# A change to a kernel

A Trainium2 kernel in raw Bass. Each change is traced through the code before it is run; then its result is given, and at the end why.

## The inputs

From the reference program:

~~~python
D_MODEL = 1024
BATCH = 1
SEQ = 512
DEPTH = 2
EPS = 1e-6
BLOCK = 128
MLA_HEADS = 8
MLA_Q_LORA = 256
MLA_KV_LORA = 128
MLA_NOPE = 64
MLA_ROPE = 32
MLA_V = 64
ROPE_BASE = 10000.0
DIL_HEADS = 8
DIL_HEAD_DIM = 64
DIL_PATTERNS = ((128, 1), (512, 4), (2048, 16))
SWA_Q_HEADS = 16
SWA_KV_HEADS = 2
SWA_HEAD_DIM = 64
SWA_WINDOW = 128
D_FF = -(-8 * D_MODEL // (3 * 256)) * 256
N_EVEN = (DEPTH + 1) // 2
N_ODD = DEPTH // 2
MIX_IN_A = MLA_Q_LORA + MLA_KV_LORA + MLA_ROPE
MIX_IN_B = 3 * DIL_HEADS * DIL_HEAD_DIM
MIX_IN = MIX_IN_A + MIX_IN_B
MIX_OUT = MLA_HEADS * MLA_V + DIL_HEADS * DIL_HEAD_DIM
MLA_QK = MLA_NOPE + MLA_ROPE
SWA_QKV = (SWA_Q_HEADS + 2 * SWA_KV_HEADS) * SWA_HEAD_DIM
SWA_OUT = SWA_Q_HEADS * SWA_HEAD_DIM
N_A = DEPTH // 2
N_B = DEPTH - N_A
GLA_HEADS = 4
GLA_DK = (D_MODEL // 2) // GLA_HEADS
GLA_DV = D_MODEL // GLA_HEADS
GLA_GATE_RANK = 16
GLA_TAU = 16.0
GLA_CHUNK = 64
GLA_SPLITS = list(np.cumsum(GLA_COLS)[:-1].tolist())
DIFF_HEADS = 8
def setup_inputs(seed=0):
    out = dict(first_inputs(seed))
    for name, value in second_inputs(seed + 1).items():
        if name != "x":
            out[name + "_2"] = value
    return out
def setup_inputs(seed=0):
    import zlib
    import numpy as np
    out = dict(_drawn_inputs(seed))
    spreads = {}
    factors = {'e_q_norm': 5.362,
     'e_kv_norm': 3.152,
     'a_head_norm_2': 5.027,
     'kv_norm_2': 6.968,
     'k_norm_2': 8.0,
     'b_norm_2': 8.0,
     'b_q_norm_2': 8.0,
     'b_head_norm_2': 7.574}
    for name, (base, spread) in spreads.items():
        noise = np.random.default_rng([zlib.crc32(name.encode()), seed]).standard_normal(out[name].shape)
        drawn = base * np.exp(spread * noise) if base else spread * noise
        out[name] = __import__('jax').numpy.asarray(drawn.astype(out[name].dtype))
    for name, factor in factors.items():
        out[name] = (out[name] * factor).astype(out[name].dtype)
    return out
~~~

## The kernel

This version passes the check below. Parts that the changes do not touch are left out, as marked.

~~~python
from contextlib import ExitStack
import numpy as np
import concourse.bass as bass
from concourse import mybir
F32 = mybir.dt.float32
F32R = mybir.dt.float32r
U32 = mybir.dt.uint32
ACT = mybir.ActivationFunctionType
ALU = mybir.AluOpType
P = 128
TOK = 512
TB = TOK // P
D = 1024
KD = D // P
# ... lines 15 to 38 left out
        self.base, self.entries, self.count = base, entries, len(entries)
def same(base, array, elems, n, first=0):
# ... lines 41 to 51 left out
        self.sem, self.base = sem, base
def wait_for(eng, mark, value):
    if isinstance(mark, Mark):
        eng.wait_ge(mark.sem, value + mark.base)
    else:
        eng.wait_ge(mark, value)
def wait_past(eng, mark, value):
    if value > 0:
        wait_for(eng, mark, value)
# ... lines 61 to 66 left out
def _build(nc, dram, ctx):
# ... lines 68 to 75 left out
    W = dram
    st_ein = stage(same, W["w_e_in"], KD * 256, 2)
    st_dilv = stage(same, W["w_e_v"], KD * 256, 2)
# ... lines 79 to 96 left out
    for layer in range(2):
        if layer == 1:
            st_dv = stage(same, W["w_b_v"], KD * 256, 4)
# ... lines 100 to 110 left out
    xh = sb("xh", [P, KD, TOK], F32R)
    xl = sb("xl", [P, KD, TOK], F32R)
# ... lines 113 to 134 left out
    (d_v,), arena_heads = area("dilv", [("v", (P, 4, TOK), F32)], arena_rest)
    (e_cqh, e_cql, e_ckh, e_ckl, e_q0, e_q1, e_k0, e_k1, e_v0, e_v1, e_p, e_t0, e_causal, e_ropeq), _ = area("mla", [
# ... lines 137 to 140 left out
         ("v0", (P, TB, P), F32), ("v1", (P, TB, P), F32),
# ... lines 142 to 157 left out
    (g_b, g_q0, g_q1, g_k0, g_k1, g_v0, g_v1, g_g0, g_g1, g_tmp0, g_tmp1, g_e0, g_e1,
     g_ks0, g_ks1, g_qs0, g_qs1, g_at, g_masks, g_cum0, g_cum1, g_r1, g_hroot), _ = area("gla", [
         ("b", (P, 4, TOK), F32),
         ("q0", (P, TOK), F32), ("q1", (P, TOK), F32), ("k0", (P, TOK), F32), ("k1", (P, TOK), F32),
         ("v0", (P, TB, 256), F32), ("v1", (P, TB, 256), F32),
# ... lines 163 to 170 left out
    (f_kh, f_kl, f_vo, f_q0, f_q1, f_k0, f_k1, f_v, f_p, f_pt, f_causal), _ = area("diff", [
# ... lines 172 to 180 left out
    ps = ctx.enter_context(nc.psum_tensor("ps", [P, 8, TOK], F32))
# ... lines 182 to 192 left out
    w_used = sem("w_used")
# ... lines 194 to 208 left out
    def mm3(pe, out, sh, sl, mh, ml, start, stop):
        pe.matmul(out, sh, mh, start=start, stop=False)
        pe.matmul(out, sh, ml, start=False, stop=False)
        return pe.matmul(out, sl, mh, start=False, stop=stop)
    def chunk_w(c, kt, cols):
        n, slot = kt * cols, c % NS
        return (wh[slot][:, 0:n].rearrange("p (k n) -> p k n", k=kt),
                wl[slot][:, 0:n].rearrange("p (k n) -> p k n", k=kt))
    CHUNKS = [entry for st in ORDER for entry in st.entries]
    prepared = {"act": 0, "dve": 0}
    def round_weights(act, upto):
        for c in range(prepared["act"], min(upto + 1, len(CHUNKS))):
            elems, slot = CHUNKS[c][1], c % NS
            act.wait_ge(w_loaded[slot], 16 * (c // NS + 1))
            act.activation(wh[slot][:, 0:elems], raw[slot][:, 0:elems], ACT.Copy).then_inc(w_rounded, 1)
            prepared["act"] = c + 1
# ... lines 225 to 232 left out
    def round_first(act, half):
        if half == 0:
            act.wait_ge(w_first, 16)
            act.activation(wh[0][:, 0:HALF], raw[0][:, 0:HALF], ACT.Copy).then_inc(w_half_rounded, 1)
        else:
            act.wait_ge(w_loaded[0], 16)
            act.activation(wh[0][:, HALF:SLOT], raw[0][:, HALF:SLOT], ACT.Copy).then_inc(w_rounded, 1)
# ... lines 240 to 268 left out
    def norm_act(act, N, ready):
# ... lines 270 to 280 left out
        for hi, _, _ in N.outs:
            for t in range(N.nt):
                m += 1
                wait_for(act, s["scaled"], m)
                act.activation(hi[:, t, :], xf[:, (m - 1) % 2, :], ACT.Copy).then_inc(s["rounded"].sem, 1)
# ... lines 286 to 303 left out
                              ALU.subtract).then_inc(s["split"].sem, 1)
# ... lines 305 to 310 left out
    class Fold:
        def __init__(self, after, hi, lo, weight, inner=None, more=False, turn=False):
# ... lines 313 to 321 left out
            self.turned = (self.s["scaled"], 7 if k == 2 else 4)
# ... lines 323 to 326 left out
    def high(act, F, hi, weight, t):
        act.activation(hi[:, t, :], h[:, t, :], ACT.Copy, scale=weight(t)).then_inc(F.s["rounded"].sem, 1)
# ... lines 329 to 331 left out
           .then_inc(F.s["split"].sem, 1)
# ... lines 333 to 386 left out
    def input_act(act, F):
# ... lines 388 to 395 left out
        round_weights(act, 1)
# ... lines 397 to 406 left out
    def root_pe(pe, F):
        s = F.s
        for j in range(2 if F.inner else 1):
            wait_for(pe, s["summed"], 2 * (KD - 1) if F.inner else KD - 1)
            pe.matmul(ps[:, F.bank + j, :], ones[:, :], sq[:, 2 + j, :], start=True, stop=True)\
              .then_inc(s["totaled"].sem, 1)
# ... lines 413 to 445 left out
        def __init__(self, st, kt, nt, xs, ready, before=0, prev=None, flip=0):
# ... lines 447 to 458 left out
    def resid_tile(pe, R, c, k):
        w_h, w_l = chunk_w(c, R.kt, R.nt * P)
        for j in range(R.nt):
            last = mm3(pe, ps[:, 2 * R.pair(c) + j, :], w_h[:, k, j * P:(j + 1) * P],
                       w_l[:, k, j * P:(j + 1) * P], R.xs[0][:, k, :], R.xs[1][:, k, :],
# ... lines 464 to 477 left out
    def resid_pe(pe, R, done=0, late=0, between={}, second=0):
        def go(n, k):
# ... lines 480 to 487 left out
            if k == R.kt - 1:
                last.then_inc(w_used, 1)
# ... lines 490 to 499 left out
    def resid_act(act, R):
        def one(c, n):
            if R.fold:
                fold_act(act, R.fold, n)
            else:
                act.wait_ge(w_used, c + 1)
            round_weights(act, c + 2)
        each_chunk(R.st, one)
    def resid_dve(dve, R):
        def one(c, n):
            par = R.pair(c)
            dve.wait_ge(w_used, c + 1)
# ... lines 512 to 528 left out
    def up_pe(pe, U):
        def one(c, n):
            w_h, w_l = chunk_w(c, KD, 256)
# ... lines 532 to 534 left out
            for k in range(KD):
                if n == 0:
                    wait_for(pe, U.fold.s["split"], k + 1)
                for j in range(2):
                    last = mm3(pe, ps[:, 2 * par + j, :], w_h[:, k, j * P:(j + 1) * P],
                               w_l[:, k, j * P:(j + 1) * P], xh[:, k, :], xl[:, k, :], k == 0, k == KD - 1)
            last.then_inc(w_used, 1)
            if n == 0 and U.root:
                root_pe(pe, U.fold)
        each_chunk(U.st, one)
    def up_act(act, U):
        s = U.s
        def one(c, n):
# ... lines 548 to 550 left out
            if U.swiglu:
                wait_for(act, s["scaled"], 2 * n + 1)
                act.activation(sq[:, par, :], sq[:, par, :], ACT.Silu).then_inc(s["acted"].sem, 1)
                round_weights(act, c + 2)
                wait_for(act, s["made"], n + 1)
                act.activation(at_tile(hidh, n), sq[:, 2 + par, :], ACT.Copy).then_inc(s["rounded"].sem, 1)
            else:
# ... lines 558 to 561 left out
                for j in range(2):
                    wait_for(act, s["acted"], 2 * n + j + 1)
                    act.activation(at_tile(hidh, 2 * n + j), sq[:, 2 + j, :], ACT.Copy).then_inc(s["rounded"].sem, 1)
                round_weights(act, c + 2)
        each_chunk(U.st, one)
    def up_dve(dve, U):
        s = U.s
        def one(c, n):
            par = U.pair(c)
            dve.wait_ge(w_used, c + 1)
# ... lines 572 to 586 left out
                                  ALU.subtract).then_inc(s["split"].sem, 1)
# ... lines 588 to 596 left out
                                      at_tile(hidh, 2 * n + j).bitcast(F32), ALU.subtract).then_inc(s["split"].sem, 1)
                split_weights(dve, c + 2)
        each_chunk(U.st, one)
    lat = sems("lat", "taken roped")
    lraw = e_t0
    k_rot = e_p[:, :, :].rearrange("p a b -> p (a b)")[:, 0:3 * TOK].rearrange("p (a b) -> p a b", a=3)
    def latents_pe(pe):
        for n in range(2):
            c = st_ein.base + n
            w_h, w_l = chunk_w(c, KD, 256)
            if n == 0:
                pe.wait_ge(w_half_split, 1)
            else:
                pe.wait_ge(w_split, c + 1)
            for k in range(KD):
                if n == 0:
                    wait_for(pe, f_attn0.s["split"], k + 1)
                    if k == KD // 2:
                        pe.wait_ge(w_split, c + 1)
                for bank, col in ((0, 0), (1, P)) if n == 0 else ((2, 0), (3, 64), (4, P)):
                    last = mm3(pe, ps[:, bank, :], w_h[:, k, col:col + P], w_l[:, k, col:col + P],
                               xh[:, k, :], xl[:, k, :], k == 0, k == KD - 1)
# ... lines 619 to 646 stand in the diff
        root_act(act, f_attn0)
        round_weights(act, st_dilv.base + 1)
        act.wait_ge(lat["roped"], 4)
        for kbuf in (e_k0, e_k1):
            for hh in range(2):
                act.activation(kbuf[64:P, hh, :], k_rot[64:P, 2, :], ACT.Copy).then_inc(key_placed, 1)
    def latents_dve(dve):
        wait_for(dve, *f_attn0.root)
        dve.wait_ge(w_used, st_ein.base + 1)
        for t in range(2):
            dve.tensor_tensor(lraw[:, t, :], ps[:, t, :], rstd[:, :], ALU.mult).then_inc(lat["taken"], 1)
        dve.wait_ge(const_loaded, 64)
        turn_dve(dve, f_attn0)
        split_weights(dve, st_dilv.base)
        dve.wait_ge(w_used, st_ein.base + 2)
        dve.tensor_tensor(lraw[:, 2, :], ps[:, 2, :], rstd[:, :], ALU.mult).then_inc(lat["taken"], 1)
        dve.wait_ge(rope_loaded, 32)
        for t, tab in enumerate((kc_tab, ks_tab)):
            dve.tensor_tensor(k_rot[64:P, t, :], ps[64:P, 3 + t, :], tab[64:P, :],
                              ALU.mult).then_inc(lat["roped"], 1)
        dve.wait_ge(lat["roped"], 2)
        dve.tensor_tensor(k_rot[64:P, 2, :], k_rot[64:P, 0, :], k_rot[64:P, 1, :],
                          ALU.add).then_inc(lat["roped"], 1)
        dve.wait_ge(lat["roped"], 3)
        dve.tensor_tensor(k_rot[64:P, 2, :], k_rot[64:P, 2, :], rstd[64:P, :], ALU.mult).then_inc(lat["roped"], 1)
        split_weights(dve, st_dilv.base + 1)
    rope_loaded = sem("rope_loaded")
    key_placed = sem("key_placed")
    att_sems = sems("att", "q_made q_staged k_staged v_staged scored masked exped inverted normed turned pt_copied "
                    "pv_done o_rounded o_taken es tab_loaded0 tab_loaded1")
    def att_counts(kind, pairs):
        two = 2 * pairs if kind == "mla" else pairs
        more = kind in ("dil", "swa")
        return dict(q_made=pairs if kind == "dil" else 0, q_staged=two, k_staged=0 if kind == "swa" else two,
                    v_staged=pairs if kind == "mla" else 0, scored=8 * pairs, masked=8 * pairs,
                    exped=(9 if kind == "swa" else 8) * pairs, inverted=pairs, normed=8 * pairs,
                    turned=8 * pairs, pt_copied=8 * pairs, pv_done=pairs, o_rounded=pairs, o_taken=pairs,
# ... lines 684 to 688 left out
        A = Att()
        A.kind, A.st, A.pairs, A.scale, A.first_out = kind, st, pairs, scale, first_out
        A.q, A.k, A.v, A.p, A.pt, A.tab = q, k, v, p, pt, tab
        A.s = marks(att_sems, att_counts(kind, pairs))
# ... lines 693 to 704 left out
    def heads_q(A, st, hh, i):
        if A.kind == "mla":
            return A.q[st][:, hh, i * P:(i + 1) * P]
        return A.q[st][64 * hh:64 * hh + 64, i * P:(i + 1) * P]
    def heads_k(A, st, hh, i):
        a, b = span(A, i)
        if A.kind == "mla":
            return A.k[st][:, hh, a:b]
        return A.k[st][64 * hh:64 * hh + 64, a:b]
    def table(A, st, hh, i):
        a, b = span(A, i)
        if A.kind == "mla":
# ... lines 717 to 724 left out
    def last_chunk(pairs, R, m):
        if m >= len(pairs):
            return R.st.base + m - len(pairs)
        A, p = pairs[m]
        return A.st.base + (2 * p + 1 if A.kind == "mla" else p)
# ... lines 730 to 734 left out
    def att_pe(pe, pairs, ready, R):
        for sm, v in ready:
            wait_for(pe, sm, v)
        def tile(bank, w_h, w_l, col, x, ks, n=KD):
            for k in ks:
                last = mm3(pe, ps[:, bank, :], w_h[:, k, col:col + P], w_l[:, k, col:col + P],
                           x[0][:, k, :], x[1][:, k, :], k == 0, k == n - 1)
            return last
        def pieces(A, p):
            s = A.s
            if A.kind == "swa":
                c = A.st.base + p
                def query(k):
                    w_h, w_l = chunk_w(c, KD, P)
# ... lines 749 to 751 left out
                    last = tile(A0, w_h, w_l, 0, (xh, xl), (k,))
                    if k == KD - 1:
                        last.then_inc(w_used, 1)
                return [lambda k=k: query(k) for k in range(KD)], (2, 2, 2, 1, 1)
            if A.kind == "dil":
                c = A.st.base + p
                def one(which, k):
                    w_h, w_l = chunk_w(c, KD, 256)
                    if k == 0:
                        if which == 0:
                            pe.wait_ge(w_split, c + 1)
                            if p == 0:
                                wait_for(pe, a_mla.s["v_staged"], 4)
                        wait_since(pe, s["k_staged" if which else "q_staged"], p)
                    last = tile(A0 + which, w_h, w_l, which * P, (xh, xl), (k,))
                    if k == KD - 1:
                        last.then_inc(w_used if which else s["q_made"].sem, 1)
                return [lambda a=a, k=k: one(a, k) for a in range(2) for k in range(KD)], (4, 3, 3, 3, 3)
            c = A.st.base + 2 * p
# ... lines 771 to 778 stand in the diff
                    last = tile(A0 + hh, w_h, w_l, hh * P, (e_cqh, e_cql), range(2), 2)
                last.then_inc(w_used, 1)
            def keys():
                w_h, w_l = chunk_w(c + 1, 1, 256)
                pe.wait_ge(w_split, c + 2)
                for hh in range(2):
                    wait_for(pe, s["q_staged"], 2 * p + hh + 1)
                    tile(A0 + hh, w_h, w_l, hh * P, (e_ckh, e_ckl), range(1), 1)\
                        .then_inc(keys_made, 1)
            def values(half):
                w_h, w_l = chunk_w(c + 1, 1, 256)
                vh = w_h[:, 0, :].rearrange("p (a b) -> p a b", a=2)[:, :, 64:P]
                vl = w_l[:, 0, :].rearrange("p (a b) -> p a b", a=2)[:, :, 64:P]
                if half == 0:
                    wait_for(pe, s["k_staged"], 2 * p + 1)
                for t in (2 * half, 2 * half + 1):
                    last = mm3(pe, ps[:, A0, t * P:(t + 1) * P], e_ckh[:, 0, t * P:(t + 1) * P],
                               e_ckl[:, 0, t * P:(t + 1) * P], vh, vl, True, True)
                if half == 1:
                    last.then_inc(w_used, 1)
            return [queries, keys, lambda: values(0), lambda: values(1)], (1, 1, 1, 0, 1)
        def scores(A, p, ns):
            s, st = A.s, p % 2
            if ns[0] == 0:
# ... lines 803 to 808 stand in the diff
                    wait_since(pe, s["masked"], 8 * (p - 1) + min(n + 3, 8))
                else:
                    wait_since(pe, s["masked"], 8 * p + n - 4 if n > 4 else 8 * (p - 1) + min(n + 6, 8))
                pe.matmul(score_block(A, n), heads_q(A, st, hh, i), heads_k(A, st, hh, i),
                          start=True, stop=True).then_inc(s["scored"].sem, 1)
        def turn(A, p, hh, g, cur=None):
            s = A.s
            if cur and A.kind != "swa":
                wait_for(pe, cur[0].s["masked"], 8 * cur[1] + 5)
            u = 8 * p + 4 * hh + 2 * g
            if A.kind == "swa":
                wait_for(pe, s["normed"], u + 2)
                wait_past(pe, s["pt_copied"], u - 2)
                for i in (2 * g, 2 * g + 1):
# ... lines 823 to 826 left out
                last.then_inc(s["turned"].sem, 2)
                return
            for i in (2 * g, 2 * g + 1):
# ... lines 830 to 834 left out
                last.then_inc(s["turned"].sem, 1)
        def pv(A, p):
# ... lines 837 to 839 left out
            if A.kind == "mla":
                wait_for(pe, s["v_staged"], p + 1)
# ... lines 842 to 904 left out
    def early(m, cur):
        return m >= 2 or cur[0].kind != "mla"
    def att_act(act, pairs, R):
        def load_table(A, p):
            if A.kind == "mla":
                return
            st = p % 2
            if A.kind == "dil" and p == 0:
                act.wait_ge(w_used, st_mla.base + 8)
# ... lines 914 to 917 left out
        def keys(A, p):
            for hh in range(2):
                act.wait_ge(keys_made, 2 * p + hh + 1)
                act.activation(A.k[p % 2][0:64, hh, :], ps[0:64, A0 + hh, :], ACT.Copy)\
                   .then_inc(A.s["k_staged"].sem, 1)
        def values(A, p):
            act.wait_ge(w_used, A.st.base + 2 * p + 2)
            act.activation(A.v[p % 3][:, :, :], ps[:, A0, :].rearrange("p (a b) -> p a b", a=TB),
                           ACT.Copy).then_inc(A.s["v_staged"].sem, 1)
# ... lines 927 to 938 left out
        def copies(A, p, hh, g):
# ... lines 940 to 942 left out
            if A.kind == "swa":
                wait_for(act, s["turned"], u + 2)
                if g == 0:
                    act.activation(pt[:, 0, 0:256], ps[:, T_BANK, 0:256], ACT.Copy).then_inc(s["pt_copied"].sem, 1)
                    act.activation(pt[:, 1, P:256], ps[:, T_BANK, 256 + P:512], ACT.Copy)\
                       .then_inc(s["pt_copied"].sem, 1)
                else:
                    act.activation(pt[:, 0:2, 256:512], ps[:, T_BANK + 1, :].rearrange("p (a b) -> p a b", a=2),
                                   ACT.Copy).then_inc(s["pt_copied"].sem, 2)
                return
            for i in (2 * g, 2 * g + 1):
                wait_for(act, s["turned"], u + i - 2 * g + 1)
                act.activation(pt[:, 0:i + 1, i * P:(i + 1) * P],
                               ps[:, T_BANK + i % 2, 0:(i + 1) * P].rearrange("p (a b) -> p a b", a=i + 1),
                               ACT.Copy).then_inc(s["pt_copied"].sem, 1)
        def output(A, p):
            wait_for(act, A.s["pv_done"], p + 1)
            act.activation(at_tile(oh, A.first_out + p), ps[:, O_BANK, :], ACT.Copy)\
               .then_inc(A.s["o_rounded"].sem, 1)
        def step(m, cur, nx, prev, pp):
            mla_next = nx and nx[0].kind == "mla"
# ... lines 964 to 968 left out
            if early(m, cur):
                round_weights(act, last_chunk(pairs, R, m + 2))
# ... lines 971 to 982 left out
            round_weights(act, last_chunk(pairs, R, m + 2 if nx else m + 3))
# ... lines 984 to 990 left out
        if pairs[0][0].kind == "mla":
            keys(*pairs[0])
            values(*pairs[0])
            round_weights(act, last_chunk(pairs, R, 1))
        att_steps(pairs, step, tail)
    def att_dve(dve, pairs, R):
# ... lines 997 to 999 left out
        def rotate(A, p):
            dve.wait_ge(w_used, A.st.base + 2 * p + 1)
# ... lines 1002 to 1004 left out
        def keys(A, p):
            dve.wait_ge(w_used, A.st.base + p + 1)
            dve.tensor_tensor(A.k[p % 2][:, :], ps[:, A1, :], rstd[:, :], ALU.mult).then_inc(A.s["k_staged"].sem, 1)
        def queries(A, p):
            if A.kind == "swa":
                dve.wait_ge(w_used, A.st.base + p + 1)
# ... lines 1011 to 1013 left out
        def masks(A, p, ns):
            s, st = A.s, p % 2
            if ns[0] == 0:
                if A.kind != "mla":
# ... lines 1018 to 1020 left out
                wait_since(dve, s["turned"], 8 * (p - 1))
            for n in ns:
# ... lines 1023 to 1025 left out
                both = 2 if A.kind == "swa" and i % 2 == 0 else 0
                wait_for(dve, s["scored"], 8 * p + n + both + 1)
# ... lines 1028 to 1054 left out
        def step(m, cur, nx, prev, pp):
# ... lines 1056 to 1064 left out
            if nx_kind == "mla":
# ... lines 1066 to 1081 left out
        A, p = pairs[0]
# ... lines 1083 to 1095 left out
    a_mla = attention("mla", st_mla, 4, 96.0 ** -0.5, (e_q0, e_q1), (e_k0, e_k1),
# ... lines 1097 to 1099 left out
    a_dil = attention("dil", st_dil, 4, 0.125, (d_q0, d_q1), (d_k0, d_k1), d_v,
# ... lines 1101 to 1108 left out
    def swa_kv_pe(pe):
        c = st_okv.base
        w_h, w_l = chunk_w(c, KD, 256)
        pe.wait_ge(w_split, c + 1)
        for k in range(KD):
            wait_for(pe, f_attn1.s["split"], k + 1)
            last = mm3(pe, ps[:, A1, :], w_h[:, k, 0:P], w_l[:, k, 0:P], xh[:, k, :], xl[:, k, :],
                       k == 0, k == KD - 1)
        last.then_inc(kv_keys, 1)
        root_pe(pe, f_attn1)
        for t in range(TB):
            for k in range(KD):
                last = mm3(pe, ps[:, O_BANK, t * P:(t + 1) * P], xh[:, k, t * P:(t + 1) * P],
                           xl[:, k, t * P:(t + 1) * P], w_h[:, k, P:2 * P], w_l[:, k, P:2 * P],
                           k == 0, k == KD - 1)
        last.then_inc(w_used, 1)
    def swa_kv_act(act):
        root_act(act, f_attn1)
        act.wait_ge(w_used, st_okv.base + 1)
        wait_for(act, *f_attn1.turned)
        for t in range(TB):
            act.activation(s_v[:, t, :], ps[:, O_BANK, t * P:(t + 1) * P], ACT.Copy, scale=roots[:, t:t + 1])\
               .then_inc(kv_taken, 1)
        round_weights(act, st_swa.base + 1)
# ... lines 1133 to 1149 left out
    def gla_pieces(pe, hd):
        c = st_gla.base + 4 * hd
        def half(which, n):
            w_h, w_l = chunk_w(c, KD, 256)
# ... lines 1154 to 1157 left out
            for k in range(4 * n, 4 * n + 4):
                last = mm3(pe, ps[:, which, :], w_h[:, k, which * P:(which + 1) * P],
                           w_l[:, k, which * P:(which + 1) * P], xh[:, k, :], xl[:, k, :],
                           k == 0, k == KD - 1)
            if n == 1:
                last.then_inc(w_used if which else G["q_made"], 1)
        def value(t):
            w_h, w_l = chunk_w(c + 1, KD, 256)
# ... lines 1166 to 1170 left out
            for k in range(KD):
                last = mm3(pe, ps[:, t // 2, (t % 2) * 256:(t % 2) * 256 + 256],
                           xh[:, k, t * P:(t + 1) * P], xl[:, k, t * P:(t + 1) * P],
                           w_h[:, k, :], w_l[:, k, :], k == 0, k == KD - 1)
            if t == 1:
                last.then_inc(G["v0_made"], 1)
            elif t == 3:
                last.then_inc(w_used, 1)
        def gate(j, n):
            w_h, w_l = chunk_w(c + 2 + j, KD, P)
# ... lines 1181 to 1183 left out
            for k in range(4 * n, 4 * n + 4):
                last = mm3(pe, ps[:, j, :], w_h[:, k, :], w_l[:, k, :], xh[:, k, :], xl[:, k, :],
                           k == 0, k == KD - 1)
            if n == 1:
                last.then_inc(w_used, 1)
# ... lines 1189 to 1191 left out
    def gla_gate_pe(pe):
        c = st_z.base
        w_h, w_l = chunk_w(c, KD, P)
        pe.wait_ge(w_split, c + 1)
        for k in range(KD):
            wait_for(pe, f_a.s["split"], k + 1)
            last = mm3(pe, ps[:, 3, :], w_h[:, k, :], w_l[:, k, :], xh[:, k, :], xl[:, k, :],
                       k == 0, k == KD - 1)
        last.then_inc(w_used, 1)
        root_pe(pe, f_a)
# ... lines 1202 to 1211 left out
    def gla_gate_act(act):
# ... lines 1213 to 1217 left out
        round_weights(act, st_gla.base + 1)
# ... lines 1219 to 1229 left out
        round_weights(act, st_gla.base + 2)
        gla_values(act, 0, 0)
        round_weights(act, st_gla.base + 3)
        gla_values(act, 0, 1)
        round_weights(act, st_gla.base + 4)
    def gla_gate_dve(dve):
# ... lines 1236 to 1239 left out
        dve.wait_ge(w_used, st_z.base + 1)
# ... lines 1241 to 1262 left out
    def gla_key(dve, hd):
        dve.wait_ge(w_used, st_gla.base + 4 * hd + 1)
# ... lines 1265 to 1267 left out
    def gla_values(act, hd, j):
        if j == 0:
            act.wait_ge(G["v0_made"], hd + 1)
        else:
            act.wait_ge(w_used, st_gla.base + 4 * hd + 2)
        if hd == 0:
            wait_for(act, *f_a.turned)
        wait_past(act, G["out_made"], 4 * (hd - 1))
        for t in (2 * j, 2 * j + 1):
            act.activation(V2[hd % 2][:, t, :], ps[:, j, (t % 2) * 256:(t % 2) * 256 + 256], ACT.Copy,
                           scale=roots[:, t:t + 1]).then_inc(G["v_taken"], 1)
    def gla_gates(dve, hd):
        for j in range(2):
            dve.wait_ge(w_used, st_gla.base + 4 * hd + 3 + j)
# ... lines 1282 to 1370 left out
    def gla_act(act):
# ... lines 1372 to 1382 left out
        def rounded(hd):
            for dv in range(2):
                act.wait_ge(G["hy2"], 2 * hd + dv + 1)
                act.activation(oh[:, 2 * hd + dv, :], g_y[:, dv, :], ACT.Copy).then_inc(G["rounded"], 1)
# ... lines 1387 to 1390 left out
        def step(hd, st, nx, prev):
            for lv, s_ in enumerate(LEVELS):
# ... lines 1393 to 1412 left out
                if lv == 2:
                    round_weights(act, st_gla.base + 4 * hd + 5)
                elif lv == 4:
                    round_weights(act, st_gla.base + 4 * hd + 6)
                elif lv == 6 and nx:
                    round_weights(act, st_gla.base + 4 * hd + 7)
# ... lines 1419 to 1425 left out
            act.activation(g_ktt[:, :], ps[:, 4, :], ACT.Copy).then_inc(G["ktt_taken"], 1)
# ... lines 1427 to 1431 left out
            if nx:
                round_weights(act, st_gla.base + 4 * hd + 8)
# ... lines 1434 to 1529 left out
    F = sems("diff", "v_staged v_placed q_made raw_staged squared sums_made logged rooted q_staged k_staged "
             "scored masked exped inverted p_scaled normed turned pt_copied pv_done o_taken")
# ... lines 1532 to 1537 left out
    def lambda_act(act):
        act.dma_start(f_lam, dram["lambda_rows"]).then_inc(L["loaded"], 16)
        act.dma_start(f_causal[:, :], dram["tab_causal"]).then_inc(L["loaded"], 16)
        root_act(act, f_b)
        for t in range(KD):
            high(act, f_b, f_kh, gain("b"), t)
        act.wait_ge(L["dots"], 2)
        act.activation(lam[:, 2:4], lam[:, 0:2], ACT.Exp).then_inc(L["exped"], 1)
    def lambda_dve(dve):
        root_dve(dve, f_b)
        for t in range(KD):
            wait_for(dve, f_b.s["rounded"], KD + t + 1)
            low(dve, f_b, f_kh, f_kl, gain("b"), t)
        dve.wait_ge(L["loaded"], 32)
        for j in range(2):
            dve.tensor_tensor_reduce(f_q1[:, 64 * j:64 * j + 64], f_lam[:, 128 * j:128 * j + 64],
                                     f_lam[:, 128 * j + 64:128 * j + 128], 1.0, 0.0, ALU.mult, ALU.add,
                                     lam[:, j:j + 1]).then_inc(L["dots"], 1)
        dve.wait_ge(L["exped"], 1)
        dve.tensor_tensor(lam[:, 4:5], lam[:, 3:4], lam[:, 2:3], ALU.subtract).then_inc(L["made"], 1)
        dve.wait_ge(L["made"], 1)
        dve.tensor_scalar(lam[:, 7:8], lam[:, 4:5], -LAMBDA_INIT, None, ALU.add).then_inc(L["made"], 1)
        dve.tensor_scalar(lam[:, 5:6], gains[:, GAINS["b_head"]:GAINS["b_head"] + 1], 1.0 - LAMBDA_INIT,
                          None, ALU.mult).then_inc(L["made"], 1)
        dve.wait_ge(L["made"], 3)
# ... lines 1563 to 1595 stand in the diff
            w_h, w_l = chunk_w(c, KD, 256)
# ... lines 1597 to 1603 stand in the diff
            x = (xh, xl) if which else (f_kh, f_kl)
            for k in range(4 * n, 4 * n + 4):
                last = mm3(pe, ps[:, which, :], w_h[:, k, which * P:(which + 1) * P],
                           w_l[:, k, which * P:(which + 1) * P], x[0][:, k, :], x[1][:, k, :],
                           k == 0, k == KD - 1)
            if n == 1:
                last.then_inc(w_used if which else F["q_made"], 1)
        def sums(p, which):
            pe.wait_ge(F["squared"], 2 * p + which + 1)
            pe.wait_ge(F["raw_staged"], 2 * p + which + 1)
            pe.matmul(ps[:, which, :], blockones[:, :], sq[:, which, :], start=True, stop=True)\
              .then_inc(F["sums_made"], 1)
        def scores(p, st, rows_of):
            if rows_of[0] == 0:
# ... lines 1618 to 1624 stand in the diff
                    wait_past(pe, F["masked"], 8 * p + n - 4 if n > 4 else 8 * (p - 1) + min(n + 6, 8))
                    rows = slice(64 * hh, 64 * hh + 64)
                    pe.matmul(ps[:, F_BANK[n], 0:(i + 1) * P], FQ[st][rows, i * P:(i + 1) * P],
                              FK[st][rows, 0:(i + 1) * P], start=True, stop=True).then_inc(F["scored"], 1)
        def turn_p(p, st, blocks):
            for i in blocks:
                u = TB * p + i
                pe.wait_ge(F["normed"], u + 1)
                wait_past(pe, F["pt_copied"], u - 1)
                pe.wait_ge(F["masked"], clip(8 * (p + 1) + 5, 8 * NHD))
                for j in range(i + 1):
                    last = pe.transpose(ps[:, T_BANK + i % 2, j * P:(j + 1) * P],
                                        f_probs(st, i)[:, j * P:(j + 1) * P], ident[:, :])
                last.then_inc(F["turned"], 1)
        def pv(p):
# ... lines 1640 to 1699 left out
    def diff_act(act):
# ... lines 1701 to 1713 left out
            act.wait_ge(F["logged"], 2 * p + which + 1)
            act.activation(sq[:, 2 + which, :], sq[:, 2 + which, :], ACT.Exp, scale=-0.5)\
               .then_inc(F["rooted"], 1)
        def exps(p, st, rows_of):
            for i, hh in [(i, hh) for i in rows_of for hh in range(2)]:
                row = 4 * hh + i
                act.wait_ge(F["masked"], 8 * p + 2 * i + hh + 1)
                x = f_probs(2 if hh else st, i)
                act.activation(x, x, ACT.Exp, scale=-1.0, bias=nmax[:, row:row + 1],
                               accum_out=rsum[:, row:row + 1]).then_inc(F["exped"], 1)
        def copy_pt(p, blocks):
            for i in blocks:
                act.wait_ge(F["turned"], TB * p + i + 1)
                wait_past(act, F["pv_done"], p)
                act.activation(f_pt[:, 0:i + 1, i * P:(i + 1) * P],
# ... lines 1729 to 1735 stand in the diff
            act.wait_ge(F["pv_done"], p + 1)
            act.wait_ge(F["v_placed"], p + 1)
            stand_alone(act.activation(at_tile(f_vo, p), ps[:, O_BANK, :], ACT.Copy)).then_inc(F["o_taken"], 1)
        def output_square(p):
            act.wait_ge(F["sums_made"], clip(2 * p + 5, 2 * NHD))
            wait_past(act, H["summed"], p)
            act.activation(sq[:, 0, :], ps[:, O_BANK, :], ACT.Square).then_inc(H["squared"], 1)
        def head_root(p):
            act.wait_ge(H["summed"], p + 1)
            act.wait_ge(F["q_staged"], clip(p + 3, NHD))
            wait_past(act, H["scaled"], p)
            act.activation(sq[:, 2, :], ps[:, O_BANK, :], ACT.Ln, bias=eps[:, 0:1], scale=1.0 / P)\
               .then_inc(H["logged"], 1)
            act.wait_ge(H["logged"], p + 1)
            act.activation(sq[:, 2, :], sq[:, 2, :], ACT.Exp, scale=-0.5).then_inc(H["rooted"], 1)
        def rounded(*tiles):
            for t in tiles:
                act.wait_ge(F["q_made"], NHD)
                act.wait_ge(H["scaled"], t + 1)
                act.activation(f_kh[:, t, :], f_vo[:, t, :], ACT.Copy).then_inc(H["rounded"], 1)
        def step(p, st, nx, prev):
# ... lines 1757 to 1775 left out
            round_weights(act, st_diff.base + p + 2)
# ... lines 1777 to 1785 left out
                output_square(prev[0])
        def tail(p, st):
            copy_pt(p, (0, 1))
            place_values(p)
            copy_pt(p, (2, 3))
            rounded(5)
            head_root(p - 1)
            rounded(6)
            output(p)
            output_square(p)
            round_weights(act, st_bout.base + 2)
            head_root(p)
            rounded(7)
        def project(p, st):
            for which in range(2):
# ... lines 1801 to 1808 stand in the diff
            if which == 0:
                dve.wait_ge(F["q_made"], p + 1)
            else:
                dve.wait_ge(w_used, st_diff.base + p + 1)
            wait_past(dve, F["k_staged" if which else "q_staged"], p)
            wait_past(dve, F["squared"], 2 * p - 1 + which)
            dve.tensor_tensor(f_raw[:, which, :], ps[:, which, :], rstd[:, :], ALU.mult)\
               .then_inc(F["raw_staged"], 1)
        def normed(p, st, which):
            to, g, nm = ((FQ[st], "q", "q_staged"), (FK[st], "k", "k_staged"))[which]
            dve.wait_ge(F["rooted"], 2 * p + which + 1)
            dve.scalar_tensor_tensor(out=to[:, :], in0=f_raw[:, which, :],
                                     scalar=gains[:, GAINS[g]:GAINS[g] + 1],
                                     in1=sq[:, 2 + which, :], op0=ALU.mult, op1=ALU.mult)\
               .then_inc(F[nm], 1)
        def mask(p, st, rows_of):
            wait_past(dve, F["exped"], 8 * p)
            wait_past(dve, F["normed"], TB * p)
            for i, hh in [(i, hh) for i in rows_of for hh in range(2)]:
# ... lines 1828 to 1830 left out
                if hh == 0:
                    wait_past(dve, F["turned"], TB * (p - 2) + i + 1)
# ... lines 1833 to 1850 left out
        def head_scale(p):
            dve.wait_ge(H["rooted"], p + 1)
            dve.wait_ge(H["squared"], p + 1)
            dve.scalar_tensor_tensor(out=at_tile(f_vo, p), in0=at_tile(f_vo, p), scalar=lam[:, 5:6],
                                     in1=sq[:, 2, :], op0=ALU.mult, op1=ALU.mult).then_inc(H["scaled"], 1)
        def split(*tiles):
            for t in tiles:
                dve.wait_ge(H["rounded"], t + 1)
                dve.tensor_tensor(f_kl[:, t, :], f_vo[:, t, :], f_kh[:, t, :].bitcast(F32), ALU.subtract)\
# ... lines 1860 to 1904 left out
    def add_ffn(layer, after):
        f_ffn.append(Fold(after, xh, xl, gain(f"ffn{layer}")))
# ... lines 1907 to 1909 left out
    def add_mlp(layer, after):
        f_mlp.append(Fold(after, xh, xl, gain(f"mlp{layer}")))
# ... lines 1912 to 1914 left out
    f_attn0 = Fold(None, xh, xl, gain("attn0"), turn=True)
# ... lines 1916 to 1919 left out
    f_attn1 = Fold(r_ffn[1], xh, xl, gain("attn1"), turn=True)
    r_oout = Resid(st_oout, KD, 2, (oh, ol), a_swa.s["o_taken"])
    add_ffn(1, r_oout)
    f_a = Fold(r_ffn[3], xh, xl, lambda t: fin_a[:, t:t + 1], inner=gain("final"), turn=True)
    r_aout = Resid(st_aout, KD, 2, (oh, ol), G["split"])
    add_mlp(0, r_aout)
    f_b = Fold(r_mlp[1], xh, xl, gain("kv"), more=True, turn=True)
# ... lines 1927 to 1930 left out
    def _(sp):
# ... lines 1932 to 1934 left out
        def load_w(c):
            array, elems, at = CHUNKS[c]
            wait_past(sp, w_used, c - NS + 1)
# ... lines 1938 to 1979 left out
        gla_pe(pe)
        for layer in range(2):
            if layer == 1:
                diff_values_pe(pe)
                diff_pe(pe)
            for half in range(2):
                up_pe(pe, u_mlp[2 * layer + half])
                resid_pe(pe, r_mlp[2 * layer + half])
    @block.scalar
    def _(act):
        act.wait_ge(consts_made, 2)
        log_exp(act)
        input_act(act, f_attn0)
        latents_act(act)
# ... lines 1994 to 2002 stand in the diff
                resid_act(act, r_ffn[1])
                swa_kv_act(act)
                att_act(act, odd_pairs, r_oout)
            resid_act(act, (r_eout, r_oout)[layer])
            up_act(act, u_ffn[2 * layer])
            resid_act(act, r_ffn[2 * layer])
            up_act(act, u_ffn[2 * layer + 1])
            log_exp(act)
        resid_act(act, r_ffn[3])
        gla_gate_act(act)
        gla_act(act)
        for layer in range(2):
            if layer == 1:
                resid_act(act, r_mlp[1])
# ... lines 2017 to 2024 left out
    def _(dve):
# ... lines 2026 to 2030 left out
        input_dve(dve, f_attn0)
# ... lines 2032 to 2057 left out
def panels(w, column_lists):
    out = []
    for cols in column_lists:
        part = w[:, cols]
        out.append(part.reshape(part.shape[0] // P, P, -1).transpose(1, 0, 2).reshape(P, -1))
    return np.ascontiguousarray(np.stack(out))
def shape_constants():
# ... lines 2065 to 2083 left out
    dil = np.stack(dil).reshape(4, 2, P, TOK).transpose(0, 2, 1, 3).reshape(4, P, 2 * TOK).astype(f)
# ... lines 2085 to 2090 left out
    swa = np.stack(swa).reshape(8, 2, P, 2 * P).transpose(0, 2, 1, 3).reshape(8, P, 4 * P).astype(f)
# ... lines 2092 to 2094 left out
    masks = np.stack(masks, 1).reshape(P, -1).astype(np.uint32)
# ... lines 2096 to 2102 left out
def lay_out(v):
    a = {k: np.asarray(x) for k, x in v.items()}
    r = np.arange
    arrays = dict(shape_constants())
    arrays["x_t"] = np.ascontiguousarray(a["x"][0].T.reshape(KD, P, TOK).transpose(1, 0, 2).reshape(P, -1))
    w = a["e_w_in"][0]
    kr = r(384, 416)
    krs = np.concatenate([r(400, 416), r(384, 400)])
    arrays["w_e_in"] = panels(w, [r(256), np.concatenate([r(256, 384), kr, kr, krs, krs])])
    cols = []
    for pr in range(4):
        for hd in (2 * pr, 2 * pr + 1):
            b = hd * 96
            cols.append(np.concatenate([r(b, b + 96), r(b + 80, b + 96), r(b + 64, b + 80)]))
    arrays["w_e_uq"] = panels(a["e_w_uq"][0], [np.concatenate(cols[2 * i:2 * i + 2]) for i in range(4)])
    arrays["w_e_ukv"] = panels(a["e_w_ukv"][0], [r(256 * i, 256 * i + 256) for i in range(4)])
# ... lines 2119 to 2125 stand in the diff
    gu, dn = [], []
    for layer in range(2):
        for half in range(2):
            s = half * HALF_FF
            gu.append(panels(a["f_w_gate_up"][layer],
                             [np.concatenate([r(s + P * i, s + P * i + P), r(FF + s + P * i, FF + s + P * i + P)])
                              for i in range(KF)]))
            dn.append(panels(a["f_w_down"][layer][s:s + HALF_FF], [r(P * i, P * i + P) for i in range(KD)]))
    arrays["w_f_gu"], arrays["w_f_dn"] = np.concatenate(gu), np.concatenate(dn)
    wo = a["o_w_qkv"][0]
    arrays["w_o_kv"] = panels(wo, [r(1024, 1280)])
    pair_cols = [np.concatenate([r(64 * i, 64 * i + 64), r(64 * (i + 8), 64 * (i + 8) + 64)]) for i in range(8)]
    arrays["w_o_q"] = panels(wo, pair_cols)
    arrays["w_o_out"] = wide(a["o_w_out"][0][np.concatenate(pair_cols)])
    wa = a["a_w_in_2"][0]
    z = np.zeros((D, P), np.float32)
    z[:, 0:16] = wa[:, 3072:3088]
    arrays["w_a_z"] = panels(z, [r(P)])
    arrays["w_a_qk"] = panels(wa, [np.concatenate([r(P * i, P * i + P), r(512 + P * i, 512 + P * i + P)])
                                   for i in range(4)])
    arrays["w_a_v"] = panels(wa, [r(1024 + 256 * i, 1280 + 256 * i) for i in range(4)])
    arrays["w_a_g"] = panels(wa, [r(2048 + P * i, 2048 + P * i + P) for i in range(8)])
    arrays["a_gate_up"] = np.ascontiguousarray(a["a_w_gate_up_2"][0])
    arrays["w_a_out"] = wide(a["a_w_out_2"][0])
    up, dn = [], []
    for layer in range(2):
        for half in range(2):
            s = half * HALF_HID
            up.append(wide(a["mlp_w1_2"][layer][:, s:s + HALF_HID]))
            dn.append(panels(a["mlp_w2_2"][layer][s:s + HALF_HID], [r(P * i, P * i + P) for i in range(KD)]))
    arrays["w_m_up"], arrays["w_m_dn"] = np.concatenate(up), np.concatenate(dn)
# ... lines 2157 to 2163 stand in the diff
    def twice(vec):
        return np.concatenate([vec, vec])[:, None]
    sinks = a["o_sinks"][0][np.stack([r(8), r(8) + 8], 1).reshape(-1)]
    parts = {
        "attn0": tiles(a["attn_norm"][0]), "attn1": tiles(a["attn_norm"][1]),
        "ffn0": tiles(a["ffn_norm"][0]), "ffn1": tiles(a["ffn_norm"][1]), "final": tiles(a["final_norm"]),
        "e_q": tiles(a["e_q_norm"][0]), "e_kv": tiles(a["e_kv_norm"][0]), "a": tiles(a["a_norm_2"][0]),
        "a_head": tiles(a["a_head_norm_2"][0]), "kv": tiles(a["kv_norm_2"]), "k": twice(a["k_norm_2"]),
        "b": tiles(a["b_norm_2"][0]), "q": twice(a["b_q_norm_2"][0]), "b_head": tiles(a["b_head_norm_2"][0]),
        "mlp0": tiles(a["mlp_norm_2"][0]), "mlp1": tiles(a["mlp_norm_2"][1]), "b_gate": tiles(a["a_b_gate_2"][0]),
        "sinks": np.broadcast_to(sinks[None, :], (P, 16)),
    }
    arrays["gains"] = np.ascontiguousarray(np.concatenate([parts[n] for n in GAINS], axis=1))
    arrays["lambda_rows"] = np.ascontiguousarray(np.broadcast_to(a["b_lambda_2"][0].reshape(1, -1), (P, 256)))
    return arrays
def kernel(**inputs):
    import concourse.bacc as bacc
    from concourse.bass_utils import run_bass_kernel_spmd
    arrays = lay_out(inputs)
    nc = bacc.Bacc("TRN2", target_bir_lowering=False, num_devices=1)
    dram = {n: nc.dram_tensor("in_" + n, list(x.shape), mybir.dt.from_np(x.dtype), kind="ExternalInput").ap()
            for n, x in arrays.items()}
    dram["out_t"] = nc.dram_tensor("out_t", [P, KD * TOK], F32, kind="ExternalOutput").ap()
    build(nc, dram)
    got = run_bass_kernel_spmd(nc, [{"in_" + n: x for n, x in arrays.items()}], core_ids=[0]).results[0]["out_t"]
    return np.ascontiguousarray(got.reshape(P, KD, TOK).transpose(1, 0, 2).reshape(D, TOK).T)[None]
~~~

## The check

Each version is built for the chip and then run in the instruction-level simulator with its race detector on. The run must end, and the outputs must be finite and agree with the reference within bounds. A version can fail by a data race, a semaphore race, a deadlock, NaN or inf, wrong values, a read of memory that it has not written, or a refusal by the build. The simulator fills memory that was never written with NaN and refuses most reads of bytes that still belong to an earlier tile.

## Change 1, to the kernel above

~~~diff
--- before.py
+++ after.py
@@ -619,28 +619,28 @@
             last.then_inc(w_used, 1)
             if n == 0:
                 root_pe(pe, f_attn0)
+    V_BANK = (6, 7, 4, 2)
     def dil_values_pe(pe, n, middle=lambda: None):
         c = st_dilv.base + n
-        w_h, w_l = chunk_w(c, KD, 256)
+        w_h, w_l = chunk_w(c, KD // 2, 512)
         pe.wait_ge(w_split, c + 1)
-        if n == 1:
-            pe.wait_ge(lat["taken"], 2)
         for t in range(TB):
             if t == 2:
                 middle()
-            for k in range(KD):
-                last = mm3(pe, ps[:, (6, 0)[n] + t // 2, (t % 2) * 256:(t % 2) * 256 + 256],
-                           xh[:, k, t * P:(t + 1) * P], xl[:, k, t * P:(t + 1) * P],
-                           w_h[:, k, :], w_l[:, k, :], k == 0, k == KD - 1)
+            if n == 0 and t == 2:
+                pe.wait_ge(lat["taken"], 3)
+                pe.wait_ge(lat["roped"], 2)
+            for k in range(KD // 2):
+                x = 4 * n + k
+                last = mm3(pe, ps[:, V_BANK[t], :], xh[:, x, t * P:(t + 1) * P], xl[:, x, t * P:(t + 1) * P],
+                           w_h[:, k, :], w_l[:, k, :], x == 0, x == KD - 1)
         last.then_inc(w_used, 1)
-    def dil_values_act(act, n):
-        act.wait_ge(w_used, st_dilv.base + n + 1)
-        if n == 0:
-            wait_for(act, *f_attn0.turned)
-        b = (6, 0)[n]
-        for t in range(TB):
-            act.activation(d_v[:, 2 * n:2 * n + 2, t * P:(t + 1) * P],
-                           ps[:, b + t // 2, (t % 2) * 256:(t % 2) * 256 + 256].rearrange("p (a b) -> p a b", a=2),
+    def dil_values_act(act):
+        act.wait_ge(w_used, st_dilv.base + 2)
+        wait_for(act, *f_attn0.turned)
+        for t in (3, 2, 0, 1):
+            act.activation(d_v[:, :, t * P:(t + 1) * P],
+                           ps[:, V_BANK[t], :].rearrange("p (a b) -> p a b", a=4),
                            ACT.Copy, scale=roots[:, t:t + 1]).then_inc(dil_values, 1)
     dil_values = sem("dil_values")
     def latents_act(act):
@@ -771,8 +771,6 @@
             def queries():
                 w_h, w_l = chunk_w(c, 2, 256)
                 pe.wait_ge(w_split, c + 1)
-                if p == 0:
-                    pe.wait_ge(dil_values, 8)
                 wait_past(pe, s["v_staged"], p)
                 wait_past(pe, s["k_staged"], 2 * p)
                 for hh in range(2):
@@ -803,6 +801,8 @@
                 wait_for(pe, s["q_staged"], 2 * (p + 1) if A.kind == "mla" else p + 1)
                 if A.kind != "swa":
                     wait_for(pe, s["k_staged"], 2 * (p + 1) if A.kind == "mla" else p + 1)
+                if A.kind == "mla" and p == 0:
+                    pe.wait_ge(dil_values, 4)
             for n in ns:
                 i, hh = n // 2, n % 2
                 if A.kind == "swa":
@@ -1563,33 +1563,32 @@
     def diff_values_pe(pe):
         for n in range(4):
             c = st_dv.base + n
-            w_h, w_l = chunk_w(c, KD, 256)
+            w_h, w_l = chunk_w(c, KD // 2, 512)
             pe.wait_ge(w_split, c + 1)
-            wait_past(pe, F["v_staged"], 4 * (n - 1))
-            if n == 1:
+            if n == 2:
                 wait_for(pe, f_b.s["logged"], 1)
             last_pair = r_mlp[1].pair(st_dv.base - 1)
-            for k in range(KD):
-                if n == 0:
-                    wait_for(pe, f_b.s["split"], k + 1)
+            for k in range(KD // 2):
+                x = 4 * (n % 2) + k
+                if n < 2:
+                    wait_for(pe, f_b.s["split"], x + 1)
                 for t in (1, 3, 2 - 2 * last_pair, 2 * last_pair):
                     if n == 0 and k == 0:
                         wait_for(pe, r_mlp[1].added, KD if t == 2 * last_pair else KD - 1)
-                    last = mm3(pe, ps[:, 4 * (n % 2) + t, 0:256], xh[:, k, t * P:(t + 1) * P],
-                               xl[:, k, t * P:(t + 1) * P], w_h[:, k, :], w_l[:, k, :],
-                               k == 0, k == KD - 1)
-                if n == 0 and k == 3:
-                    root_pe(pe, f_b)
+                    last = mm3(pe, ps[:, 4 * (n // 2) + t, :], xh[:, x, t * P:(t + 1) * P],
+                               xl[:, x, t * P:(t + 1) * P], w_h[:, k, :], w_l[:, k, :],
+                               x == 0, x == KD - 1)
             last.then_inc(w_used, 1)
-    def diff_values_act(act, n):
-        act.wait_ge(w_used, st_dv.base + n + 1)
-        if n == 0:
+            if n == 0:
+                root_pe(pe, f_b)
+    def diff_values_act(act, m):
+        act.wait_ge(w_used, st_dv.base + 2 * m + 2)
+        if m == 0:
             wait_for(act, *f_b.turned)
         for t in range(TB):
-            act.activation(f_vo[:, 2 * n:2 * n + 2, t * P:(t + 1) * P],
-                           ps[:, 4 * (n % 2) + t, 0:256].rearrange("p (a b) -> p a b", a=2), ACT.Copy,
+            act.activation(f_vo[:, 4 * m:4 * m + 4, t * P:(t + 1) * P],
+                           ps[:, 4 * m + t, :].rearrange("p (a b) -> p a b", a=4), ACT.Copy,
                            scale=roots[:, t:t + 1]).then_inc(F["v_staged"], 1)
-        round_weights(act, st_dv.base + n + 2)
     def diff_pe(pe):
         def half(p, st, which, n):
             c = st_diff.base + p
@@ -1597,7 +1596,7 @@
             if n == 0 and which == 0:
                 pe.wait_ge(w_split, c + 1)
                 if p == 0:
-                    pe.wait_ge(F["v_staged"], 12)
+                    pe.wait_ge(F["v_staged"], 4)
                     wait_for(pe, f_b.s["split"], 2 * KD)
             if n == 0:
                 wait_past(pe, F["logged"], 2 * p - 1 + which)
@@ -1618,7 +1617,7 @@
                 pe.wait_ge(F["q_staged"], p + 1)
                 pe.wait_ge(F["k_staged"], p + 1)
                 if p == 0:
-                    pe.wait_ge(F["v_staged"], 16)
+                    pe.wait_ge(F["v_staged"], 8)
             for i in rows_of:
                 for hh in range(2):
                     n = 2 * i + hh
@@ -1729,7 +1728,7 @@
                                ps[:, T_BANK + i % 2, 0:(i + 1) * P].rearrange("p (a b) -> p a b", a=i + 1),
                                ACT.Copy).then_inc(F["pt_copied"], 1)
         def place_values(p):
-            act.wait_ge(F["v_staged"], 4 * (p // 2 + 1))
+            act.wait_ge(F["v_staged"], 4 * (p // 4 + 1))
             wait_past(act, F["pv_done"], p)
             stand_alone(act.activation(f_v[:, :], at_tile(f_vo, p), ACT.Copy)).then_inc(F["v_placed"], 1)
         def output(p):
@@ -1801,8 +1800,11 @@
                 square(p, which)
             for which in range(2):
                 root(p, which)
-        for n in range(4):
-            diff_values_act(act, n)
+        round_weights(act, st_dv.base + 2)
+        diff_values_act(act, 0)
+        round_weights(act, st_dv.base + 4)
+        diff_values_act(act, 1)
+        round_weights(act, st_dv.base + 5)
         attention_steps(NHD, project, step, tail)
     def diff_dve(dve):
         def raw(p, which):
@@ -1994,9 +1996,8 @@
         norm_act(act, n_cq, [(lat["taken"], 3)])
         round_weights(act, st_mla.base)
         norm_act(act, n_ck, [])
-        dil_values_act(act, 0)
         round_weights(act, st_mla.base + 1)
-        dil_values_act(act, 1)
+        dil_values_act(act)
         att_act(act, even_pairs, r_eout)
         for layer in range(2):
             if layer == 1:
@@ -2119,7 +2120,8 @@
     q0, k0, v0 = 416, 416 + 512, 416 + 1024
     arrays["w_e_qk"] = panels(w, [np.concatenate([r(q0 + P * i, q0 + P * i + P), r(k0 + P * i, k0 + P * i + P)])
                                   for i in range(4)])
-    arrays["w_e_v"] = panels(w, [r(v0 + 256 * i, v0 + 256 * i + 256) for i in range(2)])
+    arrays["w_e_v"] = panels(w[:, v0:v0 + 512].reshape(2, 512, 512).transpose(1, 0, 2).reshape(512, 1024),
+                             [r(512), r(512, 1024)])
     def wide(m):
         return panels(m, [r(256 * i, 256 * i + 256) for i in range(m.shape[1] // 256)])
     arrays["w_e_out"] = wide(a["e_w_out"][0])
@@ -2157,7 +2159,8 @@
     both = np.concatenate([a["b_w_q_2"][0], a["w_kv_2"]], axis=1)
     arrays["w_b_qk"] = panels(both, [np.concatenate([r(P * i, P * i + P), r(1024 + P * i, 1024 + P * i + P)])
                                      for i in range(8)])
-    arrays["w_b_v"] = panels(both, [r(2048 + 256 * i, 2304 + 256 * i) for i in range(4)])
+    arrays["w_b_v"] = panels(both[:, 2048:3072].reshape(2, 512, 2, 512).transpose(1, 2, 0, 3).reshape(512, 2048),
+                             [r(512 * i, 512 * i + 512) for i in range(4)])
     arrays["w_b_out"] = wide(a["b_w_out_2"][0])
     def tiles(vec):
         return vec.reshape(-1, P).T
~~~

### Trace

1. Hunks in order.
   - `dil_values_pe`/`_act`: chunk view becomes 4x512. Banks become V_BANK (6,7,4,2). The waits are now `taken` 3 and `roped` 2, and the ACT copies total 4 instead of 8.
   - `queries` loses `dil_values` 8. `scores` gains `dil_values` 4 for mla p=0.
   - `diff_values_pe`/`_act`: same reshape, banks 4*(n//2)+t, root moved after n=0, the `v_staged` wait dropped, and `logged` moved to n==2.
   - `half` waits `v_staged` 4, `scores` waits 8, and `place_values` waits 4*(p//4+1).
   - ACT rounding for diff is regrouped to +2, +4, +5, and the even call order is changed.
   - Host panels of w_e_v and w_b_v are rearranged.

2. Do the host panels match the views?
   - w_e_v: (1024,512) reshaped (2,512,512) is [khalf,row,col]. Transposed and flattened it has column khalf*512+col. Panel 0 is rows 0..511, reshaped (4,128,512), so k=0..3. Panel 1 is rows 512..1023.
   - The kernel uses x=4*n+k with `xh[:, x, ...]`, which matches. Elements are 4*512=2048=KD*256, the size in `stage(same, W["w_e_v"], KD * 256, 2)`.
   - w_b_v: (2,512,2,512) transposed (1,2,0,3) is [row,colhalf,khalf,col], so panel i has colhalf i//2 and khalf i%2. The kernel takes x=4*(n%2)+k and bank 4*(n//2)+t, and `diff_values_act(m)` writes f_vo tiles 4m..4m+3. There are four panels, as staged.

3. Accumulation and shapes.
   - Each output is [128,512] fp32, 2048 bytes, exactly one bank; the moving width of 512 is at the limit and legal.
   - For dilv, t=0 uses bank 6 with start at n=0,k=0 and stop at n=1,k=3. Only one group occupies each bank, so no `first_mm` of a sibling clears its bits. The Trainium skill's PSUM page says that clearing covers the whole bank, so another start in banks 6,7,4,2 between the two chunks would destroy the partial sum.
   - What runs between is `middle()` and the norm sums of n_cq and n_ck, whose banks are in left-out lines. This cannot be closed from print. The choice of banks skips 0,1,3,5, which leaves room for them.

4. Are banks 4 and 2 free at t=2 of n=0?
   - `latents_pe` n=1 wrote banks 2,3,4. DVE reads bank 2 in the third `taken` op, and banks 3 and 4 in the two `roped` ops (`ps[64:P, 3 + t, :]`).
   - PE waits `taken` 3 and `roped` 2 before t=2 writes bank 4 and t=3 writes bank 2. Both reads have incremented by then.
   - Bank 7 is now written at t=1, before `middle()`. Could the root of f_attn0 still be there? PE first passes `w_split` for st_dilv.base, and DVE issues that split after the rstd products and `turn_dve`, which follow root_act's reading. Closed for the root.

5. Can those new waits lock?
   - DVE reaches `taken` 3 after `split_weights(dve, st_dilv.base)` and w_used ein+2, which PE gave before dilv. Then `rope_loaded` 32 is needed, from a DMA whose issuing place is left out.
   - ACT has rounded dilv+1 before waiting `roped` 4, so it gates neither wait. Nothing printed in that chain needs w_used of dilv.
   - Banks 0 and 1 lost the wait `taken` 2, but `taken` 3 on the same queue is stronger.

6. Even ACT order: norm_cq, round mla.base, norm_ck, round mla.base+1, then the values.
   - Rounding needs a load that waits for an older chunk's use. PE reaches dilv 1 without any ACT value copy, so w_used dilv+2 arrives.
   - `dil_values_act` copies [P,4,128] from each bank into `d_v[:, :, t*P:...]`, scaled by roots column t, after `turned`. Four increments meet the new wait of 4.

7. Removed wait in `queries`: does mla p=0 write a bank that ACT is still copying?
   - Queries and keys write A0 and A0+1, and values write A0. The old code drained values from 0 and 1 before queries, and the GLA and diff projections write `ps[:, which, :]`, so A0=0 is indicated, though its definition is unseen. V_BANK has no 0 or 1.
   - Scores, and the turns and pv that PE issues after them, come after `pe.wait_ge(dil_values, 4)`.
   - Does that wait lock? ACT runs dil_values_act before `keys(*pairs[0])`, and PE's queries and keys do not hold it back. It closes.

8. Diff PE by hand.
   - n=0: split 1..4, banks 1, 3, then the two pair banks, with `added` KD-1 or KD as before. Then root_pe.
   - n=1: split 5..8, same banks 0..3, x=4..7, accumulating; stop at x=7.
   - n=2: `logged` 1, then banks 4..7. Where is the root bank? The passing n=0 filled 0..3 around root_pe, and its n=1, on 4..7, waited for `logged`. So the root lies in 4..7, and moving that wait to n=2 covers it. Had it been in 0..3, the old partial sums would have been cleared.
   - The dropped `v_staged` wait guarded reuse of 0..3 by old n=2; no bank is reused now.

9. Diff ACT and rounding.
   - resid_act of r_mlp[1] rounds through dv+1. ACT rounds dv+2, then waits w_used dv+2, for which PE needs only dv and dv+1.
   - Then it rounds dv+3 and dv+4. The older-chunk use that those loads need, of dv and dv+1, has already arrived, and PE does n=2 with dv+2 already rounded. Then w_used dv+4 needs dv+3, already rounded. Then dv+5.
   - The DVE splits are left out, but they follow rounding. `logged` comes from root_act before these calls, and root_pe feeds it after n=0. No cycle is printed.

10. Diff consumers.
    - `half` p=0 writes banks 0 and 1 after `v_staged` 4, the four copies of m=0 that read banks 0..3.
    - `scores` p=0 waits 8, so banks 4..7 are drained before F_BANK, T_BANK and O_BANK.
    - `place_values`: p=0 and 3 need tiles 0..3, count 4; p=4 and 7 need count 8. `output(p)` overwrites tile p only after its placement, and both value passes precede every step on ACT.

11. Weighing: layouts, counts and visible bank guards agree. The riskiest access is the dilv group left open in banks 4 and 2 across the norm sums. Its entry is closed by `pe.wait_ge(lat["roped"], 2)` with `taken` 3, while the norm banks stay unseen. The forecast is a pass, with the remaining doubt on a bank clash there.

Verdict before the run: it passes the check (chance of passing: 82 in 100).

### Result

The version passed the check. It also gave the right result on a Trainium2 chip.

## Why change 1 passed

A near version failed with a data race:

~~~text
PsumBankConflict: PSUM bank conflict (core 0): PE WRITE(ps) and the earlier DVE READ(ps) both use PSUM bank 4, partitions 64-95, and nothing orders them: the earlier instruction is DVE instruction #35 and engine PE is only synchronized with DVE instructions through #32.
Prior Instruction I-14981 : DVE TensorTensor out=[dt.float32@mla_p_71_set+164352:[[2560, 64], [1, 512]]] in=[dt.float32@ps_set+264192:[[4096, 64], [1, 512]], dt.float32@xf_set+66048:[[1024, 64], [1, 512]]] op=AluOpType.mult  update:S[lat_roped]++1
[cut]
~~~

From that version to this one:

~~~diff
--- before.py
+++ after.py
@@ -628,6 +628,7 @@
             if t == 2:
                 middle()
-            if n == 0 and t == 3:
+            if n == 0 and t == 2:
                 pe.wait_ge(lat["taken"], 3)
+                pe.wait_ge(lat["roped"], 2)
             for k in range(KD // 2):
                 x = 4 * n + k
~~~

The weakest place is the early write of banks still holding latents. `latents_pe` leaves the third latent in bank 2 and the rotary key projections, which DVE has yet to multiply by the rope tables, in banks 3 and 4. `V_BANK = (6, 7, 4, 2)` then sends t=2 to bank 4 and t=3 to bank 2, both already in n=0. DVE reads bank 2 in the third `taken` op and banks 3 and 4 in the first two `roped` ops. `pe.wait_ge(lat["taken"], 3)` and `pe.wait_ge(lat["roped"], 2)` at t=2 stand before both writes.

The near version waited only for `taken` 3, and only at t=3. Its message names a PE write and DVE instruction #35, a TensorTensor that updates `lat_roped`. Its input offset 264192 is 64 × 4096 + 2048, that is partition 64, bank 4: the `roped` op of `ks_tab`. PE was synchronized with DVE only through #32, likely by the `w_split` wait. The PE instruction is not named; likely it is a t=2 matmul.

The rule, in the PSUM skill page and in the message, is that two engines need an order on one bank and quadrant. The page adds that the chip raises an error instead of stalling. The near version on a chip: not run. In the old code the values used banks 6, 7, 0 and 1, never 4 or 2, with `taken` 2 guarding banks 0 and 1.

The trace in hindsight. The forecast was right. Step 4 decided it: it lists the DVE reads of banks 2, 3 and 4 and closes them with `taken` 3 and `roped` 2 before t=2. The near version has no `roped` 2 and waits for `taken` 3 one tile later. Step 3 left open whether the norm sums or `middle()` touch banks 6, 7, 4 or 2 while the groups are open; the simulator pass and the correct chip result settle that these runs gave right values. Step 7 rested on A0=0 as a guess, step 8 inferred the root bank from the old wait order, and steps 5 and 9 rested on left-out issue places, splits and the slot count.

To carry over. When matmul outputs move to other PSUM banks, list every earlier read of each new bank on the other engines, and check that PE waits for the last of those reads before the first write, not merely before a later tile.
